# Store-completion waits between the retention/pool mixer and the second feed-forward block, plus a wait around the per-layer gain reload

A Trainium2 kernel in raw Bass, reviewed for correctness before it was run.

## The reference

~~~python
import jax, jax.numpy as jnp
from jax import lax
import numpy as np
D_MODEL = 1024
BATCH = 1
SEQ = 256
DEPTH = 2
DEC_BATCH = 8
DEC_SEQ = 4
PAST_LEN = 2048
PAGE_SIZE = 128
N_RET_HEADS = 8
RET_QK_DIM = 64
RET_V_DIM = D_MODEL // N_RET_HEADS
RET_CHUNK = 128
ROPE_BASE = 10000.0
QK_W = N_RET_HEADS * RET_QK_DIM
V_W = N_RET_HEADS * RET_V_DIM
POOL_WINDOWS = (2, 4, 8, 16)
N_POOL_GROUPS = 4
POOL_IN = D_MODEL // 2
POOL_GROUP_IN = POOL_IN // N_POOL_GROUPS
POOL_GROUP_OUT = D_MODEL // N_POOL_GROUPS
POOL_BUF = 15
D_IN = 2 * QK_W + 2 * V_W + POOL_IN + 2 * D_MODEL
D_FF = ((8 * D_MODEL // 3 + 127) // 128) * 128
EPS = 1e-6
kernel_name = 'hybrid_retention_pool_macaron_step'
def _rmsnorm(x, g):
    xf = x.astype(jnp.float32)
    y = xf * lax.rsqrt(jnp.mean(xf * xf, axis=-1, keepdims=True) + EPS)
    return (y * g.astype(jnp.float32)).astype(x.dtype)
def _swiglu(h, w_in, w_out):
    a = h @ w_in
    gate, up = jnp.split(a, 2, axis=-1)
    return (jax.nn.silu(gate) * up) @ w_out
def _rotate(x, pos):
    half = x.shape[-1] // 2
    inv = jnp.power(jnp.float32(ROPE_BASE), -jnp.linspace(0.0, 1.0, half, dtype=jnp.float32))
    ang = pos[:, None] * inv[None, :]
    cos = jnp.cos(ang)[None, :, None, :]
    sin = jnp.sin(ang)[None, :, None, :]
    x1, x2 = x[..., :half], x[..., half:]
    return jnp.concatenate([x1 * cos - x2 * sin, x1 * sin + x2 * cos], axis=-1)
def _log_gamma():
    return jnp.log1p(-jnp.exp2(-5.0 - jnp.arange(N_RET_HEADS, dtype=jnp.float32)))
def _retention(q, k, v, s0, chunk):
    B, T, H, _ = q.shape
    n = T // chunk
    lg = _log_gamma()
    i = jnp.arange(chunk, dtype=jnp.float32)
    dist = i[:, None] - i[None, :]
    dmask = jnp.where(dist[None] >= 0, jnp.exp(lg[:, None, None] * jnp.maximum(dist, 0.0)[None]), 0.0)
    xi = jnp.exp(lg[:, None] * (i[None, :] + 1.0))
    wk = jnp.exp(lg[:, None] * (chunk - 1.0 - i[None, :]))
    g_c = jnp.exp(lg * chunk)
    def to_chunks(a):
        return a.reshape(B, n, chunk, H, a.shape[-1]).transpose(1, 0, 3, 2, 4)
    def step(s, qkv):
        qc, kc, vc = qkv
        sc = jnp.einsum('bhik,bhjk->bhij', qc, kc) * dmask[None]
        o = (jnp.einsum('bhij,bhjv->bhiv', sc, vc)
             + jnp.einsum('bhik,bhkv->bhiv', qc, s) * xi[None, :, :, None])
        s = s * g_c[None, :, None, None] + jnp.einsum('bhjk,bhjv->bhkv', kc * wk[None, :, :, None], vc)
        return s, o
    s, o = lax.scan(step, s0, (to_chunks(q), to_chunks(k), to_chunks(v)))
    o = o.transpose(1, 0, 3, 2, 4).reshape(B, T, H, v.shape[-1])
    return o, s
def _pool_branch(u, buf, pos0, w_pool, scale):
    B, T, _ = u.shape
    ext = jnp.concatenate([buf.astype(u.dtype), u], axis=1)
    cs = jnp.cumsum(ext.astype(jnp.float32), axis=1)
    cs = jnp.pad(cs, ((0, 0), (1, 0), (0, 0)))
    end = cs[:, POOL_BUF + 1:]
    pos = pos0 + jnp.arange(T, dtype=jnp.int32)
    means = []
    for g, w in enumerate(POOL_WINDOWS):
        sl = slice(g * POOL_GROUP_IN, (g + 1) * POOL_GROUP_IN)
        start = cs[:, POOL_BUF + 1 - w: POOL_BUF + 1 - w + T, sl]
        cnt = jnp.minimum(pos + 1, w).astype(jnp.float32)[None, :, None]
        means.append((end[..., sl] - start) / cnt)
    mean = jnp.concatenate(means, axis=-1)
    d = (mean - u.astype(jnp.float32)).astype(u.dtype).reshape(B, T, N_POOL_GROUPS, POOL_GROUP_IN)
    y = jnp.einsum('btgc,gcd->btgd', d, w_pool).reshape(B, T, D_MODEL) * scale
    return y, ext[:, -POOL_BUF:]
def _mixer(h, s0, buf0, pos0, chunk, w_in, w_pool, pool_scale, w_out):
    B, T, _ = h.shape
    z = h @ w_in
    idx = [QK_W, 2 * QK_W, 2 * QK_W + V_W, 2 * QK_W + 2 * V_W,
           2 * QK_W + 2 * V_W + POOL_IN, 2 * QK_W + 2 * V_W + POOL_IN + D_MODEL]
    q, k, v, g_ret, u, gate_a, gate_b = jnp.split(z, idx, axis=-1)
    pos = (pos0 + jnp.arange(T, dtype=jnp.int32)).astype(jnp.float32)
    q = _rotate(q.astype(jnp.float32).reshape(B, T, N_RET_HEADS, RET_QK_DIM), pos)
    k = _rotate(k.astype(jnp.float32).reshape(B, T, N_RET_HEADS, RET_QK_DIM), pos) * (RET_QK_DIM ** -0.5)
    v = v.astype(jnp.float32).reshape(B, T, N_RET_HEADS, RET_V_DIM)
    o, s_new = _retention(q, k, v, s0.astype(jnp.float32), chunk)
    o = o * lax.rsqrt(jnp.mean(o * o, axis=-1, keepdims=True) + EPS)
    ret = (o.reshape(B, T, V_W) * jax.nn.silu(g_ret.astype(jnp.float32))).astype(h.dtype)
    pool, buf_new = _pool_branch(u, buf0, pos0, w_pool, pool_scale)
    merged = jax.nn.sigmoid(gate_a) * ret + jax.nn.sigmoid(gate_b) * pool
    return merged @ w_out, s_new.astype(h.dtype), buf_new
def _trunk(x, ret0, pool0, pos0, chunk, norm_ffn1, w_ffn1_in, w_ffn1_out, norm_mix, w_in, w_pool,
           pool_scale, w_out, norm_ffn2, w_ffn2_in, w_ffn2_out, norm_final):
    ret_states, pool_states = [], []
    for l in range(DEPTH):
        x = x + 0.5 * _swiglu(_rmsnorm(x, norm_ffn1[l]), w_ffn1_in[l], w_ffn1_out[l])
        m, s_new, b_new = _mixer(_rmsnorm(x, norm_mix[l]), ret0[l], pool0[l], pos0, chunk,
                                 w_in[l], w_pool[l], pool_scale[l], w_out[l])
        x = x + m
        x = x + 0.5 * _swiglu(_rmsnorm(x, norm_ffn2[l]), w_ffn2_in[l], w_ffn2_out[l])
        ret_states.append(s_new)
        pool_states.append(b_new)
    return _rmsnorm(x, norm_final), jnp.stack(ret_states), jnp.stack(pool_states)
def setup_inputs(seed: int = 0) -> dict:
    key = jax.random.key(seed)
    ks = jax.random.split(key, 20)
    f32 = jnp.float32
    nrm = lambda k, shape, s: jax.random.normal(k, shape, f32) * s
    return {
        'x_prompt': nrm(ks[0], (BATCH, SEQ, D_MODEL), 1.0),
        'x_sample': nrm(ks[1], (DEC_BATCH, DEC_SEQ, D_MODEL), 1.0),
        'state_ret': nrm(ks[2], (DEPTH, DEC_BATCH, N_RET_HEADS, RET_QK_DIM, RET_V_DIM), 0.5),
        'state_pool': nrm(ks[3], (DEPTH, DEC_BATCH, POOL_BUF, POOL_IN), 1.0),
        'norm_ffn1': 1.0 + nrm(ks[4], (DEPTH, D_MODEL), 0.02),
        'w_ffn1_in': nrm(ks[5], (DEPTH, D_MODEL, 2 * D_FF), D_MODEL ** -0.5),
        'w_ffn1_out': nrm(ks[6], (DEPTH, D_FF, D_MODEL), D_FF ** -0.5),
        'norm_mix': 1.0 + nrm(ks[7], (DEPTH, D_MODEL), 0.02),
        'w_in': nrm(ks[8], (DEPTH, D_MODEL, D_IN), D_MODEL ** -0.5),
        'w_pool': nrm(ks[9], (DEPTH, N_POOL_GROUPS, POOL_GROUP_IN, POOL_GROUP_OUT), POOL_GROUP_IN ** -0.5),
        'pool_scale': 1.0 + nrm(ks[10], (DEPTH, D_MODEL), 0.02),
        'w_out': nrm(ks[11], (DEPTH, D_MODEL, D_MODEL), D_MODEL ** -0.5),
        'norm_ffn2': 1.0 + nrm(ks[12], (DEPTH, D_MODEL), 0.02),
        'w_ffn2_in': nrm(ks[13], (DEPTH, D_MODEL, 2 * D_FF), D_MODEL ** -0.5),
        'w_ffn2_out': nrm(ks[14], (DEPTH, D_FF, D_MODEL), D_FF ** -0.5),
        'norm_final': 1.0 + nrm(ks[15], (D_MODEL,), 0.02),
    }
def reference(x_prompt, x_sample, state_ret, state_pool, norm_ffn1, w_ffn1_in, w_ffn1_out, norm_mix,
              w_in, w_pool, pool_scale, w_out, norm_ffn2, w_ffn2_in, w_ffn2_out, norm_final):
    T_p = x_prompt.shape[1]
    T_s = x_sample.shape[1]
    B_p = x_prompt.shape[0]
    chunk_p = RET_CHUNK if T_p % RET_CHUNK == 0 else T_p
    ret0_p = jnp.zeros((DEPTH, B_p, N_RET_HEADS, RET_QK_DIM, RET_V_DIM), x_prompt.dtype)
    pool0_p = jnp.zeros((DEPTH, B_p, POOL_BUF, POOL_IN), x_prompt.dtype)
    y_prompt, state_ret_prompt, state_pool_prompt = _trunk(
        x_prompt, ret0_p, pool0_p, 0, chunk_p, norm_ffn1, w_ffn1_in, w_ffn1_out, norm_mix, w_in,
        w_pool, pool_scale, w_out, norm_ffn2, w_ffn2_in, w_ffn2_out, norm_final)
    y_sample, state_ret_sample, state_pool_sample = _trunk(
        x_sample, state_ret, state_pool, PAST_LEN, T_s, norm_ffn1, w_ffn1_in, w_ffn1_out, norm_mix,
        w_in, w_pool, pool_scale, w_out, norm_ffn2, w_ffn2_in, w_ffn2_out, norm_final)
    return (y_prompt, y_sample, state_ret_prompt, state_ret_sample, state_pool_prompt, state_pool_sample)
_drawn_inputs = setup_inputs
def setup_inputs(seed=0):
    import zlib
    import numpy as np
    out = dict(_drawn_inputs(seed))
    spreads = {}
    factors = {'norm_ffn1': 4.168, 'pool_scale': 21.839, 'norm_ffn2': 5.736, 'norm_final': 8.139}
    for name, (base, spread) in spreads.items():
        noise = np.random.default_rng([zlib.crc32(name.encode()), seed]).standard_normal(out[name].shape)
        drawn = base * np.exp(spread * noise) if base else spread * noise
        out[name] = __import__('jax').numpy.asarray(drawn.astype(out[name].dtype))
    for name, factor in factors.items():
        out[name] = (out[name] * factor).astype(out[name].dtype)
    return out
~~~

## The kernel before

This version failed with a data race:

~~~text
RaceCondition: Single-core race (core 0)
WRITE(hl) without proper synchronization with prior op READ(z) that updates prow_out to 16, but this WRITE only waited on prow_out >= 0. The prior op is SDMA packets on HWDGE queue of Activation (qActDynamicHW) engines 0,1,2,3,4,5,6,7,8,9,10,11,12,13,14 (#39 on engine 0).
Prior Instruction I-4251 : ACT DMACopy out=[dt.float32@out_state_pool_prompt_set:R[Activation_tmp_4249][[512, 15], [1, 512]], R64[Activation_bcreg1_lo:Activation_bcreg1_hi]] in=[dt.float32@z_set+93312:[[1152, 15], [1, 512]], R64[Activation_bcreg1_lo:Activation_bcreg1_hi]] queue=qActDynamicHW mode=Copy oob_is_err=True cce_op=AluOpType.bypass single_packet=False ant_dge_precooked=True  update:S[prow_out]+=16
Current Instruction I-5753 : DVE TensorTensor out=[dt.float32r@hl_set:R[DVE_tmp_5760][[6336, 128], [1, 288]]] in=[dt.float32@fh1_set:[[288, 128], [1, 288]], dt.float32@hh_set:R[DVE_tmp_5758][[6336, 128], [1, 288]]] op=AluOpType.subtract  update:S[hl_done]++1
~~~

Parts that the change does not touch are left out, as marked.

~~~python
from contextlib import ExitStack
import concourse.bass as bass
from concourse import mybir
F32 = mybir.dt.float32
F32R = mybir.dt.float32r
ALU = mybir.AluOpType
ACT = mybir.ActivationFunctionType
P = 128
def plan(shapes):
    class G:
        pass
    g = G()
    _, g.SEQ, g.D = shapes["x_prompt"]
    g.NB, g.NS, _ = shapes["x_sample"]
    g.L, _, g.H, g.DK, g.DV = shapes["state_ret"]
    g.BUF, g.PIN = shapes["state_pool"][2:]
    g.FF = shapes["w_ffn1_out"][1]
    g.NG = shapes["w_pool"][1]
    g.KD = g.D // P
    g.KF = g.FF // P
    g.TS = g.NB * g.NS
    g.T = g.SEQ + g.TS
# ... lines 23 to 60 left out
def decoder_step(nc, g, a, o):
    T, TS, SEQ, KD, KF, NB, NS, NG, QH, BUF = g.T, g.TS, g.SEQ, g.KD, g.KF, g.NB, g.NS, g.NG, g.QH, g.BUF
    ctx = ExitStack()
    with ctx:
        def sem(name):
            return ctx.enter_context(nc.semaphore(name))
        def sb(name, shape, dt=F32, stack=ctx):
            return stack.enter_context(nc.sbuf_tensor(name, shape, dt))
# ... lines 69 to 78 left out
        NVEC = 4 * g.L + 1
# ... lines 80 to 122 left out
        PR = P - TS - BUF
        prow = z[:, :, :].rearrange("p n t -> p (n t)")[:, 0:g.PIN]
        HALF_IN = 16 * (2 + NB)
        W_STEPS = 1 + NG * (NG + 1) // 2 + 3 * NG
        def samples(row):
            return row[:, g.PSEG:g.EXT].rearrange("p (b r) -> p b r", r=g.SEG)
        big = [ctx.enter_context(nc.psum_tensor(f"acc{k}", [P, 512], F32)) for k in range(4)]
        msc = [None] * 4 + [ctx.enter_context(nc.psum_tensor(f"misc{k}", [P, 512], F32)) for k in range(4, 8)]
# ... lines 131 to 140 left out
        x_turned, x_start, vec_turned, vec_done, gl_done = (
            sem(n) for n in ("x_turned", "x_start", "vec_turned", "vec_done", "gl_done"))
        x_done, xh_done, xl_done = sem("x_done"), sem("xh_done"), sem("xl_done")
        sq_done, ssq_done = sem("sq_done"), sem("ssq_done")
        mean_done, rms_done, r_done = sem("mean_done"), sem("rms_done"), sem("r_done")
        gate_done, up_done, silu_done, h_done, hh_done, hl_done = (
            sem(n) for n in ("gate_done", "up_done", "silu_done", "h_done", "hh_done", "hl_done"))
        hist_in, hist_turned, hist_done, zu_done, ext_done, w_step, d_tmp, d_done = (
            sem(n) for n in ("hist_in", "hist_turned", "hist_done", "zu_done", "ext_done", "w_step", "d_tmp", "d_done"))
        pool_done, pq_done, prow_turned, prow_done, prow_out = (
            sem(n) for n in ("pool_done", "pq_done", "prow_turned", "prow_done", "prow_out"))
        half_in, z_done, swap_done, rsin_done, rcos_done, rot_done = (
            sem(n) for n in ("half_in", "z_done", "swap_done", "rsin_done", "rcos_done", "rot_done"))
# ... lines 154 to 158 left out
        snew_done, so_done, pnew_done, sp_done = (sem(n) for n in ("snew_done", "so_done", "pnew_done", "sp_done"))
        so_out = [sem(f"so_out{k}") for k in range(2)]
        sp_out = sem("sp_out")
        sig_done, sg_done, normed, gated_g, gated_a, gated_b, merged, mh_done, ml_done = (
            sem(n) for n in ("sig_done", "sg_done", "normed", "gated_g", "gated_a", "gated_b", "merged", "mh_done",
# ... lines 164 to 167 left out
        ROWS = [(c, P) for c in range(g.CH)] + [(g.CH, TS)]
        @block.sync
        def _(eng):
# ... lines 171 to 175 left out
            for l in range(g.L):
                eng.dma_start(o["state_pool_sample"][l, :, 0:BUF - NS, :], a["state_pool"][l, :, NS:BUF, :])\
                   .then_inc(old_rows, 16)
            def load(l, s, p, src_a, dst_a, src_b, dst_b):
                eng.wait_ge(lo_done, 2 * (l * g.SLOTS + s) + 2)
                eng.dma_start(dst_a, src_a).then_inc(raw_landed[p], 16)
                eng.dma_start(dst_b, src_b).then_inc(raw_landed[p], 16)
            def load_two(l, s, p, w, ca, cb):
                rows = w.rearrange("(k p) c -> p k c", p=P)
                dst = raw[p][:, 0:g.UK].rearrange("p (k t c) -> p k t c", t=2, c=P)
                load(l, s, p, rows[:, :, bass.ds(ca, P)], dst[:, :, 0, :], rows[:, :, bass.ds(cb, P)], dst[:, :, 1, :])
            def load_one(l, s, p, w, c):
                rows = w.rearrange("(k p) c -> p k c", p=P)
                dst = raw[p][:, 0:g.UF].rearrange("p (k c) -> p k c", c=P)
                h = KF // 2
                load(l, s, p, rows[:, 0:h, bass.ds(c, P)], dst[:, 0:h, :], rows[:, h:KF, bass.ds(c, P)], dst[:, h:KF, :])
            def ffn(l, s0, w_in, w_out):
                with eng.Fori(0, KF // 2) as i:
                    for p in range(2):
                        load_two(l, s0 + 2 * i + p, p, w_in[l], (2 * i + p) * P, g.FF + (2 * i + p) * P)
                with eng.Fori(0, KD // 2) as i:
                    for p in range(2):
                        load_one(l, s0 + KF + 2 * i + p, p, w_out[l], (2 * i + p) * P)
            with eng.Fori(0, g.L) as l:
                ffn(l, g.S_F1I, a["w_ffn1_in"], a["w_ffn1_out"])
                w = a["w_in"][l]
                for n in range(NG // 2):
                    load_two(l, g.S_U + n, n % 2, w, g.C_U + 2 * n * P, g.C_U + (2 * n + 1) * P)
                with eng.Fori(0, 2) as i:
                    for n in range(2):
                        load_two(l, g.S_Q + 10 * i + n, n, w, g.C_Q + (2 * i + n) * P, g.C_K + (2 * i + n) * P)
                    for n, c in enumerate((g.C_V, g.C_G, g.C_GA, g.C_GB)):
                        for m in range(2):
                            col = c + (4 * i + 2 * m) * P
                            load_two(l, g.S_Q + 10 * i + 2 + 2 * n + m, m, w, col, col + P)
                with eng.Fori(0, KD // 4) as i:
                    for p in range(2):
                        load_two(l, g.S_WO + 2 * i + p, p, a["w_out"][l], (4 * i + 2 * p) * P, (4 * i + 2 * p + 1) * P)
                ffn(l, g.S_F2I, a["w_ffn2_in"], a["w_ffn2_out"])
            for c, n in ROWS:
                eng.wait_ge(y_evac, len(ROWS) + c + 1)
                dst = o["y_prompt"][0, c * P:(c + 1) * P, :] if c < g.CH else o["y_sample"].rearrange("b s d -> (b s) d")
                eng.dma_start(dst, tok[0:n, c, :]).then_inc(y_out, 16)
            eng.wait_ge(y_out, 16 * len(ROWS))
            eng.wait_ge(old_rows, 16 * g.L)
            eng.wait_ge(prow_out, 32 * g.L)
            for k in range(2):
                eng.wait_ge(so_out[k], 2 * 16 * 2 * 2 * g.L)
            eng.wait_ge(sp_out, 16 * 2 * g.L)
        PAIRS = g.SLOTS // 2
        HALF = g.SLOT // 2
        U_F1I, U_F1O, U_U, U_Q, U_WO, U_F2I, U_F2O = (
            n // 2 for n in (g.S_F1I, g.S_F1O, g.S_U, g.S_Q, g.S_WO, g.S_F2I, g.S_F2O))
        X_L = 3 * KD
        def number(l, u, p):
            return l * g.SLOTS + 2 * u + p
        def done(l, u, p, half=1):
            return 2 * number(l, u, p) + half + 1 + 4
        @block.tensor
        def _(eng):
            def half_slot(l, u, p, half, tiles, depth, xhi, xlo, ready):
                h = depth // 2
                eng.wait_ge(lo_done, 2 * number(l, u, p) + half + 1 + 4)
                for k in range(half * h, half * h + h):
                    ready(k)
                    for t in range(tiles):
                        at = half * HALF + ((k - half * h) * tiles + t) * P
                        w = slice(at, at + P)
                        acc = big[2 * p + t][:, 0:T]
                        eng.matmul(acc, whi[p][:, w], xhi[:, k, :], start=(k == 0), stop=False)
                        eng.matmul(acc, whi[p][:, w], xlo[:, k, :], start=False, stop=False)
                        mm = eng.matmul(acc, wlo[p][:, w], xhi[:, k, :], start=False, stop=(k == depth - 1))
                mm.then_inc(half_used, 1)
            def slot(l, u, p, tiles, depth, xhi, xlo, ready):
                for half in range(2):
                    half_slot(l, u, p, half, tiles, depth, xhi, xlo, ready)
            def x_ready(l, made):
                return lambda k: eng.wait_ge(xl_done, l * X_L + made + k + 1)
            def always(k):
                pass
            def mean(n):
                eng.wait_ge(ssq_done, 9 * n)
                eng.matmul(msc[5][:, 0:T], C("mean_d"), ssq[:, :], start=True, stop=True).then_inc(mean_done, 1)
            def ffn(l, f, u_in, u_out, made, n, free0):
                def pair(i, first):
                    for p in range(2):
                        if first:
                            eng.wait_ge(x_done, free0[p])
                        else:
                            eng.wait_ge(up_done, f * KF + 2 * i + p - 1)
                        slot(l, u_in + i, p, 2, KD, xh, xl, x_ready(l, made) if first and p == 0 else always)
                        if first and p == 0:
                            mean(n)
                pair(0, True)
                with eng.Fori(1, KF // 2) as i:
                    pair(i, False)
                def pair_out(i, first):
                    for p in range(2):
                        if first:
                            eng.wait_ge(up_done, f * KF + KF - 1 + p)
                        else:
                            eng.wait_ge(x_done, l * X_L + made + 2 * i + p - 1)
                        def h_ready(k):
                            if k in (0, KF - 2, KF - 1):
# ... lines 280 to 297 left out
            with eng.Fori(0, g.L) as l:
                ffn(l, 2 * l, U_F1I, U_F1O, 0, 3 * l + 1, (l * X_L, l * X_L))
                for p in range(2):
                    eng.wait_ge(x_done, l * X_L + KD - 1 + p)
                    slot(l, U_U, p, 2, KD, xh, xl, x_ready(l, KD) if p == 0 else always)
                    if p == 0:
# ... lines 304 to 410 left out
                                eng.wait_ge(osq_done, Q4 + 1 + h)
                                omean(h, msc[2 + h])
                            for h in range(2):
                                eng.wait_ge(ksm_done, Q4 + 1 + h)
                                state(h, msc[6 + h])
                        if n == 8:
                            for h in range(2, 4):
                                eng.wait_ge(ksm_done, Q4 + 1 + h)
                                eng.wait_ge(so_done, Q4 + h - 1)
                                state(h, msc[4 + h])
                            eng.wait_ge(orms_done, Q4 + 3)
                            state_prompt(msc[4])
                    for n in range(10):
                        p = n % 2
                        if n < 2:
                            eng.wait_ge(zu_done, NG * l + 2 * (n + 1))
                        eng.wait_ge(z_done, 5 * Q4 + 2 * n)
                        slot(l, U_Q + 5 * i + n // 2, p, 2, KD, xh, xl, always)
                        misc(n)
                for s in range(KD // 2):
                    if s < 2:
                        eng.wait_ge(z_done, 40 * (l + 1) + 2 * s)
                    else:
                        eng.wait_ge(x_done, l * X_L + KD + 2 * (s - 1))
                    slot(l, U_WO + s // 2, s % 2, 2, KD, mh, ml,
                         (lambda k: eng.wait_ge(ml_done, KD * l + k + 1)) if s == 0 else always)
                    if s == 0:
                        eng.wait_ge(sp_done, 2 * (l + 1))
                        for n in range(NG):
                            t = eng.transpose(msc[4][:, n * P:(n + 1) * P], zu[:, n, T - P:T], C("ident"))
                        t.then_inc(prow_turned, 1)
                ffn(l, 2 * l + 1, U_F2I, U_F2O, 2 * KD, 3 * l + 3,
                    (l * X_L + 2 * KD - 2, l * X_L + 2 * KD))
            mean(3 * g.L + 1)
            for m in range(KD):
                eng.wait_ge(y_done, m + 1)
                for c, n in ROWS:
                    t = eng.transpose(ybank[2 * c + m // 4][0:n, (m % 4) * P:(m % 4 + 1) * P],
                                      x[:, m, c * P:c * P + n], C("ident"))
                t.then_inc(y_turned, 1)
        def split_size(n):
            return {2: g.UK, 1: g.UF}[n] // 2
        def both_ends(eng, n, body):
            body(0, True, False)
            with eng.Fori(1, n - 1) as i:
                body(i, False, False)
            body(n - 1, False, True)
        @block.scalar
        def _(eng):
            def hi(l, u, p, half, tiles):
                n = split_size(tiles)
                if half == 0:
                    eng.wait_ge(raw_landed[p], 32 * (l * PAIRS + u + 1))
                eng.wait_ge(half_used, 2 * number(l, u, p) + half + 1)
                s = slice(half * HALF, half * HALF + n)
                eng.activation(whi[p][:, s], raw[p][:, half * n:(half + 1) * n], ACT.Copy).then_inc(hi_done, 1)
            def ahead(l, u, p, tiles):
                if tiles:
                    for half in range(2):
                        hi(l, u + 1, p, half, tiles)
            def root(n):
                eng.wait_ge(mean_done, n)
                eng.wait_ge(r_done, n - 1)
                eng.activation(rb[:, :], msc[5][:, 0:T], ACT.Sqrt, bias=C("eps")).then_inc(rms_done, 1)
            def gained(l, made, m, gain):
                eng.wait_ge(x_done, l * X_L + made + m + 1)
                eng.activation(xh[:, m, :], x[:, m, :], ACT.Copy, scale=gl[:, bass.ds(gain * KD + m, 1)])\
                   .then_inc(xh_done, 1)
            def ffn(l, f, u_in, u_out, made, n, gain, after):
                def pair(i, first, last):
                    for p in range(2):
                        j = f * KF + 2 * i + p
                        ahead(l, u_in + i, p, 1 if last else 2)
                        if first and p == 0:
                            root(n)
                        eng.wait_ge(gate_done, j + 1)
                        eng.activation(fs[p][:, :], fa[p][:, :], ACT.Silu).then_inc(silu_done, 1)
                        eng.wait_ge(h_done, j + 1)
                        eng.activation(hh[:, 2 * i + p, :], fh[p][:, :], ACT.Copy).then_inc(hh_done, 1)
                both_ends(eng, KF // 2, pair)
                def pair_out(i, first, last):
                    for p in range(2):
                        ahead(l, u_out + i, p, after if last else 1)
                        gained(l, made, 2 * i + p, gain)
                both_ends(eng, KD // 2, pair_out)
            eng.wait_ge(vec_done, 1)
            for m in range(KD):
                eng.wait_ge(x_start, m + 1)
                eng.activation(xh[:, m, :], x[:, m, :], ACT.Copy, scale=vecT[:, m:m + 1]).then_inc(xh_done, 1)
            with eng.Fori(0, g.L) as l:
                for p in range(2):
                    for half in range(2):
                        hi(l, 0, p, half, 2)
                eng.wait_ge(gl_done, l + 1)
                ffn(l, 2 * l, U_F1I, U_F1O, 0, 3 * l + 1, 1, 2)
# ... lines 506 to 521 left out
                with eng.Fori(0, 2) as i:
# ... lines 523 to 566 left out
                    def state_store(h):
                        eng.wait_ge(so_done, Q4 + h + 1)
                        for b2 in range(2):
                            eng.dma_start(o["state_ret_sample"][l].rearrange("(b two) h k v -> two k h b v", two=2)
                                          [b2, :, 4 * i + h], so[h % 2][b2 * g.DK:(b2 + 1) * g.DK, :, :])\
                               .then_inc(so_out[h % 2], 16)
                    def upper(h):
                        eng.wait_ge(merged, Q4 + h + 1)
                        eng.activation(mh[:, 4 * i + h, :], oh[:, h, :], ACT.Copy).then_inc(mh_done, 1)
                    for n in range(10):
# ... lines 577 to 597 left out
                            for h in range(2):
                                o_out(h, msc[4 + h])
                            for h in range(2, 4):
                                sigmoid_g(h)
                        if n == 6:
                            for t in (12, 13):
                                sigmoid(t)
                            for h in range(2, 4):
                                o_out(h, msc[4 + h])
                            for h in range(2):
                                o_root(h, msc[4 + h])
                        if n == 7:
                            for h in range(2, 4):
                                o_root(h, msc[2 + h])
                            for h in range(2):
                                state_store(h)
                            for t in (14, 15):
                                sigmoid(t)
                        if n == 8:
                            for t in (16, 17):
                                sigmoid(t)
                            eng.wait_ge(pnew_done, half_no + 1)
                            eng.wait_ge(sp_out, 16 * half_no)
                            eng.activation(sp[:, :, :], msc[4][0:g.DK, :].rearrange("p (h v) -> p h v", v=P), ACT.Copy)\
                               .then_inc(sp_done, 1)
                            eng.wait_ge(sp_done, half_no + 1)
                            eng.dma_start(o["state_ret_prompt"][l, 0, bass.ds(QH * i, QH)].rearrange("h k v -> k h v"),
                                          sp[:, :, :]).then_inc(sp_out, 16)
                            for h in range(2, 4):
                                state_store(h)
                        if n == 9:
                            for h in range(2):
                                upper(h)
                            for t in (18, 19):
                                sigmoid(t)
                            for h in range(2, 4):
                                upper(h)
                for s in range(KD // 2):
                    ahead(l, U_WO + s // 2, s % 2, 2)
                    for m in range(2 * s, 2 * s + 2):
                        gained(l, KD, m, 2)
                    if s == 0:
                        eng.wait_ge(prow_turned, l + 1)
                        eng.activation(prow, msc[4][:, 0:g.PIN], ACT.Copy).then_inc(prow_done, 1)
                        eng.wait_ge(prow_done, l + 1)
                        eng.dma_start(o["state_pool_prompt"][l, 0], prow[PR:PR + BUF, :]).then_inc(prow_out, 16)
                        eng.dma_start(o["state_pool_sample"][l, :, BUF - NS:BUF, :], prow[PR + BUF:P, :]).then_inc(prow_out, 16)
                ffn(l, 2 * l + 1, U_F2I, U_F2O, 2 * KD, 3 * l + 3, 4, None)
            root(3 * g.L + 1)
            for e, (c, n) in enumerate([(c, n) for _ in range(2) for c, n in ROWS]):
                half = e // len(ROWS)
                eng.wait_ge(y_turned, KD // 2 * (half + 1))
                w = g.D // 2
                eng.activation(tok[0:n, c, half * w:(half + 1) * w], ybank[2 * c + half][0:n, 0:w], ACT.Copy)\
                   .then_inc(y_evac, 1)
        @block.vector
        def _(eng):
            def lo(l, u, p, half, tiles):
                n = split_size(tiles)
                eng.wait_ge(hi_done, 2 * number(l, u, p) + half + 1)
                s = slice(half * HALF, half * HALF + n)
                eng.tensor_tensor(wlo[p][:, s], raw[p][:, half * n:(half + 1) * n], whi[p][:, s].bitcast(F32), ALU.subtract).then_inc(lo_done, 1)
            def ahead(l, u, p, half, tiles):
                if tiles:
                    lo(l, u + 1, p, half, tiles)
            def invert(n):
                eng.wait_ge(rms_done, n)
                eng.reciprocal(rb[:, :], rb[:, :]).then_inc(r_done, 1)
            def lower_x(l, made, m, gain):
                eng.wait_ge(xh_done, l * X_L + KD + made + m + 1)
                eng.scalar_tensor_tensor(xl[:, m, :], x[:, m, :], gl[:, bass.ds(gain * KD + m, 1)],
                                         xh[:, m, :].bitcast(F32), ALU.mult, ALU.subtract).then_inc(xl_done, 1)
            def ffn(l, f, u_in, u_out, made, n, gain, after):
                def lower_h(j, p):
                    eng.wait_ge(hh_done, f * KF + j + 1)
                    eng.tensor_tensor(hl[:, j, :], fh[p][:, :], hh[:, j, :].bitcast(F32), ALU.subtract).then_inc(hl_done, 1)
                def pair(i, first, last):
                    for p in range(2):
                        j = 2 * i + p
                        ahead(l, u_in + i, p, 0, 1 if last else 2)
                        if first and p == 0:
                            invert(n)
                            eng.wait_ge(r_done, n)
                        else:
                            lower_h(j - 1, 1 - p)
                        eng.wait_ge(half_used, done(l, u_in + i, p))
                        eng.tensor_tensor(fa[p][:, :], big[2 * p][:, 0:T], rb[:, :], ALU.mult).then_inc(gate_done, 1)
                        eng.tensor_tensor(fb[p][:, :], big[2 * p + 1][:, 0:T], rb[:, :], ALU.mult).then_inc(up_done, 1)
                        ahead(l, u_in + i, p, 1, 1 if last else 2)
                        eng.wait_ge(silu_done, f * KF + j + 1)
                        eng.wait_ge(up_done, f * KF + j + 1)
                        eng.tensor_tensor(fh[p][:, :], fs[p][:, :], fb[p][:, :], ALU.mult).then_inc(h_done, 1)
                both_ends(eng, KF // 2, pair)
                lower_h(KF - 1, 1)
                def pair_out(i, first, last):
                    for p in range(2):
                        m = 2 * i + p
                        for half in range(2):
                            ahead(l, u_out + i, p, half, after if last else 1)
                        eng.wait_ge(half_used, done(l, u_out + i, p))
                        eng.scalar_tensor_tensor(x[:, m, :], big[2 * p][:, 0:T], 0.5, x[:, m, :], ALU.mult, ALU.add)\
                           .then_inc(x_done, 1)
                        lower_x(l, made, m, gain)
                both_ends(eng, KD // 2, pair_out)
            eng.sem_inc(lo_done, 4)
            eng.sem_inc(z_done, 2)
            eng.wait_ge(vec_turned, 1)
            eng.tensor_copy(vecT[:, :], msc[7][:, 0:NVEC * KD]).then_inc(vec_done, 1)
            eng.wait_ge(vec_done, 1)
            for m in range(KD):
                eng.wait_ge(x_turned, m + 1)
                eng.tensor_copy(x[:, m, :], big[m % 4][:, 0:T]).then_inc(x_start, 1)
                eng.wait_ge(xh_done, m + 1)
                eng.scalar_tensor_tensor(xl[:, m, :], x[:, m, :], vecT[:, m:m + 1], xh[:, m, :].bitcast(F32),
                                         ALU.mult, ALU.subtract).then_inc(xl_done, 1)
            with eng.Fori(0, g.L) as l:
                eng.tensor_copy(gl[:, :], vecT[:, bass.ds(l * 4 * KD, 5 * KD)]).then_inc(gl_done, 1)
                for p in range(2):
                    for half in range(2):
                        lo(l, 0, p, half, 2)
                eng.wait_ge(gl_done, l + 1)
                ffn(l, 2 * l, U_F1I, U_F1O, 0, 3 * l + 1, 1, 2)
                for p in range(2):
                    ahead(l, U_U, p, 0, 2)
                    if p == 0:
                        invert(3 * l + 2)
                        eng.wait_ge(r_done, 3 * l + 2)
                    eng.wait_ge(half_used, done(l, U_U, p))
                    for t in range(2):
                        eng.tensor_tensor(zu[:, 2 * p + t, :], big[2 * p + t][:, 0:T], rb[:, :], ALU.mult)\
                           .then_inc(zu_done, 1)
                    ahead(l, U_U, p, 1, 2)
                with eng.Fori(0, 2) as i:
                    half_no = 2 * l + i
                    Q4 = 4 * half_no
                    def mask(name, h, n):
                        s = g.Q[name].start + h * n
                        return qc[:, s:s + n]
                    def cosine(n):
                        eng.wait_ge(z_done, 5 * Q4 + 2 + n + 1)
                        eng.tensor_tensor(rot[:, n, :], z[:, n, :], C("cosk" if n % 2 else "cosq"), ALU.mult)\
                           .then_inc(rcos_done, 1)
                    def rotate(n, bank):
                        eng.wait_ge(swap_done, Q4 + n + 1)
                        eng.wait_ge(rcos_done, Q4 + n + 1)
                        eng.tensor_tensor(z[:, n, :], bank[:, 0:T], C("sink" if n % 2 else "sinq"), ALU.mult)\
                           .then_inc(rsin_done, 1)
                        eng.wait_ge(rsin_done, Q4 + n + 1)
                        eng.tensor_tensor(rot[:, n, :], rot[:, n, :], z[:, n, :], ALU.add).then_inc(rot_done, 1)
                    def decayed(h, bank):
                        eng.wait_ge(scores_done, Q4 + h + 1)
                        m = mask("mask", h, SEQ)
                        eng.tensor_tensor(sc[h][:, 0:SEQ], bank[:, 0:SEQ], m, ALU.mult).then_inc(sc_step, 1)
                        eng.tensor_tensor(sc[h][:, SEQ:SEQ + P], bank[:, SEQ:SEQ + P], m[:, 0:P], ALU.mult).then_inc(sc_step, 1)
                        eng.tensor_tensor(scs[h][:, :], bank[0:TS, SEQ + P:SEQ + P + TS], mask("smask", h, TS)[0:TS, :],
                                          ALU.mult).then_inc(sc_step, 1)
                        eng.tensor_tensor(q2[h][:, :], bank[:, SEQ + P + TS:SEQ + P + 2 * TS], mask("qmask", h, TS),
                                          ALU.mult).then_inc(scores_evac, 1)
                    def k_out(t, bank):
                        eng.wait_ge(k_turned, 2 * half_no + t + 1)
                        wk = Q("wk").rearrange("p (c h) -> p c h", h=QH)[:, :, 2 * t:2 * t + 2]
                        for c in range(g.CH):
                            ins = eng.tensor_tensor(
                                kt[:, c, 2 * t:2 * t + 2, :],
# ... lines 762 to 767 left out
                    def new_state(h, bank):
                        eng.wait_ge(snew_done, Q4 + h + 1)
                        eng.wait_ge(so_out[h % 2], 32 * (2 * half_no + h // 2))
                        eng.scalar_tensor_tensor(so[h % 2][:, :, :], st[:, :, h, :], mask("decay", h, 1),
                                                 bank[:, :].rearrange("p (b v) -> p b v", v=P), ALU.mult, ALU.add)\
# ... lines 773 to 777 left out
                    def ring_free(n):
                        if n < 4:
                            eng.wait_ge(prow_out, 32 * l)
                            eng.wait_ge(gated_b, Q4)
                        elif n < 8:
# ... lines 783 to 794 left out
                            ring_free(2 * n + t)
                            eng.tensor_tensor(z[:, (2 * n + t) % 4, :], big[2 * p + t][:, 0:T], rb[:, :], ALU.mult)\
                               .then_inc(z_done, 1)
                        ahead(l, u, p, 1, 2)
                        if n < 2:
                            for t in range(2 * n, 2 * n + 2):
                                cosine(t)
                        if n == 1:
                            for t in range(2):
                                rotate(t, msc[4 + t])
                        if n == 2:
                            for t in range(2, 4):
                                rotate(t, msc[2 + t])
                        if n == 3:
                            eng.wait_ge(half_in, HALF_IN * (half_no + 1))
                            for h in range(2):
                                decayed(h, msc[4 + h])
                        if n == 4:
                            for h in range(2, 4):
                                decayed(h, msc[2 + h])
                        if n == 5:
                            for t in range(2):
                                k_out(t, msc[6 + t])
                        if n == 6:
                            for h in range(2):
                                invert_o(h)
                        if n == 7:
                            for h in range(2):
                                new_state(h, msc[6 + h])
                            for h in range(2, 4):
                                invert_o(h)
                        if n == 8:
                            for h in range(2, 4):
                                new_state(h, msc[4 + h])
                        if n == 9:
                            for h in range(4):
                                lower(h)
                for s in range(KD // 2):
                    u, p = U_WO + s // 2, s % 2
                    ahead(l, u, p, 0, 2)
                    eng.wait_ge(half_used, done(l, u, p))
                    for t in range(2):
                        eng.tensor_tensor(x[:, 2 * s + t, :], big[2 * p + t][:, 0:T], x[:, 2 * s + t, :], ALU.add)\
                           .then_inc(x_done, 1)
                    ahead(l, u, p, 1, 2)
                    for t in range(2):
                        lower_x(l, KD, 2 * s + t, 2)
                ffn(l, 2 * l + 1, U_F2I, U_F2O, 2 * KD, 3 * l + 3, 4, None)
            invert(3 * g.L + 1)
            eng.wait_ge(r_done, 3 * g.L + 1)
            for m in range(KD):
                eng.scalar_tensor_tensor(x[:, m, :], x[:, m, :], gl[:, 4 * KD + m:4 * KD + m + 1], rb[:, :],
                                         ALU.mult, ALU.mult).then_inc(y_done, 1)
        @block.gpsimd
        def _(eng):
            def squares(n, m, s, value):
                eng.wait_ge(s, value)
                eng.wait_ge(ssq_done, 9 * n + m + 1)
                eng.tensor_tensor(sqt[:, :], x[:, m, :], x[:, m, :], ALU.mult).then_inc(sq_done, 1)
                eng.wait_ge(sq_done, KD * n + m + 1)
                eng.tensor_tensor(ssq[:, :], ssq[:, :], sqt[:, :], ALU.add).then_inc(ssq_done, 1)
            def clear(n):
                eng.wait_ge(mean_done, n)
                eng.tensor_tensor(ssq[:, :], C("cosq"), C("cosq"), ALU.subtract).then_inc(ssq_done, 1)
            eng.wait_ge(const_in, 16)
            clear(0)
            for m in range(KD):
                squares(0, m, x_start, m + 1)
            with eng.Fori(0, g.L) as l:
                clear(3 * l + 1)
                with eng.Fori(0, KD) as m:
                    squares(3 * l + 1, m, x_done, l * X_L + m + 1)
                eng.wait_ge(hist_done, NG * (l + 1))
                zero = C("cosq")[:, 0:NG * BUF].rearrange("p (n r) -> p n r", r=BUF)
                eng.tensor_tensor(ext[:, :, 0:BUF], zero, zero, ALU.subtract).then_inc(w_step, 1)
                steps = 1
                for n in range(NG):
                    eng.wait_ge(ext_done, 2 * (NG * l + n + 1))
                    src, w = ext[:, n, :], 1
                    for k in range(n + 1):
                        eng.wait_ge(w_step, W_STEPS * l + steps)
                        dst, e = win[k % 2], 2 * w - 1
                        eng.tensor_tensor(dst[:, e:g.EXT], src[:, e:g.EXT], src[:, e - w:g.EXT - w], ALU.add)\
                           .then_inc(w_step, 1)
                        steps += 1
                        src, w = dst, 2 * w
                    eng.wait_ge(w_step, W_STEPS * l + steps)
                    inv = C("inv")[:, n * 16:(n + 1) * 16]
                    eng.tensor_tensor(dp[:, n, 0:16], src[:, BUF:BUF + 16], inv, ALU.mult).then_inc(w_step, 1)
                    eng.tensor_scalar(dp[:, n, 16:SEQ], src[:, BUF + 16:g.PSEG], 1.0 / w, None, ALU.mult).then_inc(w_step, 1)
                    eng.tensor_scalar(dp[:, n, SEQ:T].rearrange("p (b s) -> p b s", s=NS),
                                      samples(src)[:, :, BUF:g.SEG], 1.0 / w, None, ALU.mult).then_inc(w_step, 1)
                    steps += 3
                    eng.wait_ge(w_step, W_STEPS * l + steps)
                    eng.tensor_tensor(dp[:, n, :], dp[:, n, :], zu[:, n, :], ALU.subtract).then_inc(d_done, 1)
# ... lines 890 to 932 left out
                for n, made in ((3 * l + 2, KD), (3 * l + 3, 2 * KD)):
                    clear(n)
                    with eng.Fori(0, KD) as m:
                        squares(n, m, x_done, l * X_L + made + m + 1)
def _constants(g):
    import numpy as np
    f = np.float32
    PAST_LEN, ROPE_BASE, EPS = 2048, 10000.0, 1e-6
    POOL_WINDOWS = (2, 4, 8, 16)
# ... lines 942 to 953 left out
    pos = np.concatenate([np.arange(g.SEQ), np.tile(PAST_LEN + np.arange(g.NS), g.NB)]).astype(f)
# ... lines 955 to 986 left out
def kernel(**inputs):
# ... lines 988 to 1004 left out
    a = {n: nc.dram_tensor("in_" + n, v.shape, F32, kind="ExternalInput").ap() for n, v in arrays.items()}
    o = {n: nc.dram_tensor("out_" + n, s, F32, kind="ExternalOutput").ap() for n, s in outs.items()}
# ... lines 1007 to 1010 left out
~~~

## The change

The feed-forward buffers share SBUF with mixer buffers whose contents are still being stored to DRAM when the second feed-forward block starts. A helper, `mixer_stored`, makes ScalarE and VectorE wait until the layer's pool rows, prompt state and sample states have been stored before either engine writes those buffers. VectorE also waits for its last gain-scaled subtraction before it reloads `gl` for the next layer. The final waits on the sync engine are rewritten in the same form, with the same totals.

~~~diff
--- before.py
+++ after.py
@@ -219,10 +219,10 @@
             eng.wait_ge(y_out, 16 * len(ROWS))
             eng.wait_ge(old_rows, 16 * g.L)
             eng.wait_ge(prow_out, 32 * g.L)
             for k in range(2):
-                eng.wait_ge(so_out[k], 2 * 16 * 2 * 2 * g.L)
-            eng.wait_ge(sp_out, 16 * 2 * g.L)
+                eng.wait_ge(so_out[k], 2 * 2 * 32 * g.L)
+            eng.wait_ge(sp_out, 32 * g.L)
         PAIRS = g.SLOTS // 2
         HALF = g.SLOT // 2
         U_F1I, U_F1O, U_U, U_Q, U_WO, U_F2I, U_F2O = (
             n // 2 for n in (g.S_F1I, g.S_F1O, g.S_U, g.S_Q, g.S_WO, g.S_F2I, g.S_F2O))
@@ -454,8 +454,13 @@
             body(0, True, False)
             with eng.Fori(1, n - 1) as i:
                 body(i, False, False)
             body(n - 1, False, True)
+        def mixer_stored(eng, l):
+            eng.wait_ge(prow_out, 32 * (l + 1))
+            eng.wait_ge(sp_out, 32 * (l + 1))
+            for k in range(2):
+                eng.wait_ge(so_out[k], 2 * 2 * 32 * (l + 1))
         @block.scalar
         def _(eng):
             def hi(l, u, p, half, tiles):
                 n = split_size(tiles)
@@ -641,8 +646,9 @@
                         eng.activation(prow, msc[4][:, 0:g.PIN], ACT.Copy).then_inc(prow_done, 1)
                         eng.wait_ge(prow_done, l + 1)
                         eng.dma_start(o["state_pool_prompt"][l, 0], prow[PR:PR + BUF, :]).then_inc(prow_out, 16)
                         eng.dma_start(o["state_pool_sample"][l, :, BUF - NS:BUF, :], prow[PR + BUF:P, :]).then_inc(prow_out, 16)
+                mixer_stored(eng, l)
                 ffn(l, 2 * l + 1, U_F2I, U_F2O, 2 * KD, 3 * l + 3, 4, None)
             root(3 * g.L + 1)
             for e, (c, n) in enumerate([(c, n) for _ in range(2) for c, n in ROWS]):
                 half = e // len(ROWS)
@@ -710,8 +716,9 @@
                 eng.wait_ge(xh_done, m + 1)
                 eng.scalar_tensor_tensor(xl[:, m, :], x[:, m, :], vecT[:, m:m + 1], xh[:, m, :].bitcast(F32),
                                          ALU.mult, ALU.subtract).then_inc(xl_done, 1)
             with eng.Fori(0, g.L) as l:
+                eng.wait_ge(xl_done, l * X_L + KD)
                 eng.tensor_copy(gl[:, :], vecT[:, bass.ds(l * 4 * KD, 5 * KD)]).then_inc(gl_done, 1)
                 for p in range(2):
                     for half in range(2):
                         lo(l, 0, p, half, 2)
@@ -838,8 +845,9 @@
                            .then_inc(x_done, 1)
                     ahead(l, u, p, 1, 2)
                     for t in range(2):
                         lower_x(l, KD, 2 * s + t, 2)
+                mixer_stored(eng, l)
                 ffn(l, 2 * l + 1, U_F2I, U_F2O, 2 * KD, 3 * l + 3, 4, None)
             invert(3 * g.L + 1)
             eng.wait_ge(r_done, 3 * g.L + 1)
             for m in range(KD):
~~~

## The check

The check is the build for the chip, then a run in the instruction-level simulator with its race detector on. The run must end, and the outputs must be finite and agree with the reference within bounds. The ways it can end:

A. it passes
B. a data race: two accesses to the same memory (SBUF, PSUM or DRAM) that nothing orders, a PSUM bank conflict among them
C. a semaphore race: a wait that different increments can meet, or an increment or clear that is not ordered with a wait and can change what the wait sees
D. deadlock or hang: instructions wait on each other for ever, whether the build finds the cycle, the simulator stops, or the run times out
E. NaN or inf turns up in an output or on the way
F. wrong values: finite, but they differ from the reference by more than the check allows
G. a read of memory that was never written or still holds another tile's data, or an access out of bounds
H. the build refuses the kernel: no space, an operand or instruction that the hardware rules do not allow, or a check of the builder such as low-precision accumulation
I. the chip stops the program with an error

## The review, before the run

**The reported race.** VectorE writes `hl[:, 0, :]` in the second `ffn` while the `prow` DMA still reads `z`. The only earlier wait was `ring_free`'s `prow_out >= 32 * l`, which is 0 for layer 0. `mixer_stored(eng, l)` now stands before that `ffn` on both writing engines. VectorE writes `hl`, `fa`, `fb` and `fh`; ScalarE writes `hh` and `fs`.

**Counts.** The DMA page of the Trainium skill says that only the full 16 increments of a DMA mean its data has landed, so totals matter.
- `prow_out`: two DMAs per layer give 32. The wait is `32 * (l + 1)`, which needs both.
- `sp_out`: one DMA per half and two halves give 32 per layer. The wait matches.
- `so_out[k]`: each `state_store` issues two DMAs (32). Two heads per half have `h % 2 == k`, and there are two halves, so 128 per layer. `2 * 2 * 32 * (l + 1)` matches.
- Final sync waits: `2*16*2*2*L` and `2*2*32*L` are both 128L; `16*2*L` equals `32*L`.

No later DMA on these semaphores can be issued before the wait passes, so a partial mix of increments cannot meet it.

**Deadlock.** All these DMAs are issued by ScalarE before its own `mixer_stored`. The `prow` pair goes out at `s == 0` of the output projection. VectorE finishes its four projection slots before it waits, so ScalarE's `gained` calls receive their `x_done`. No cycle found.

**The `gl` reload.** `xl_done` gains KD initially and 3·KD per layer. `l * X_L + KD` is 8 for layer 0 and 32 for layer 1, exactly the increments already issued. ScalarE's reads of `gl` are covered because each `lower_x` waits on `xh_done`.

**Other accesses in the shared region before the second `ffn`.**
- PE reads of `mh`, `ml` and `zu`: VectorE waits on `half_used` for later slots. ScalarE waits on `gate_done` and `h_done`, which come after those.
- GpSimd mixer work ends in `merged`. ScalarE's `upper` waits for it, and VectorE's `lower` presumably follows `mh_done`.
- ScalarE's write of `prow` precedes the DMAs now waited for.

**Layer 1 reuse.**
- PE's reads of `hh` and `hl` end before `x_done` reaches `l * X_L + KD`. GpSimd waits for that in `squares` before writing `ext`. VectorE waits on `half_used` before `zu`.
- `so` is guarded by `32 * (2 * half_no + h // 2)`, which is 128 at layer 1, head 0.
- `z` is guarded by `prow_out >= 32 * l`.
- `x`, `xh`, `xl`: `x_done` makes 24 per layer, and `x_ready`, `gained` and `lower_x` all use consistent offsets.
- `rb`: ScalarE's `root` follows `x_done`, which comes after the last VectorE read of `rb`.
- `ssq`: nine increments per norm; `mean(3 * g.L + 1)` waits 9·(3L+1), which is reached.
- `z_done`: the seed of 2 plus 20 per half agrees with `5 * Q4 + 2 * n` and `40 * (l + 1) + 2 * s`.
- `w_step`: 1 + 10 + 12 = 23 per layer, matching `W_STEPS`.

**PSUM.** ScalarE's copy out of `msc[4]` comes before the `xh_done` increments of later tiles. PE waits for these through `xl_done` before it goes far into the second `ffn`. At the tail, `y_done` follows all reads of the accumulators, and the two output halves use different banks.

**Numerics and build.** No arithmetic, shape or dtype changes. Waits with expressions in `l` are already used in these loops, and `mixer_stored` is in scope for both blocks.

**Least trusted place.** The omitted ScalarE parts issue the `hist_in` and `half_in` loads into buffers that may share this region. The failed run stopped in layer 0's second `ffn`, so layer 1's copies of those loads are not known to have run. The visible ordering of ScalarE puts them after `x_done` of the first `ffn`, which would cover them unless something is prefetched earlier.

Chances: A 0.66, B 0.17, C 0.02, D 0.03, E 0.01, F 0.07, G 0.02, H 0.01, I 0.01.

Forecast: A

## The result

The version passed the check.

## Why

**What the two runs decide.** The version before stopped on VectorE's write to `hl` while the first `prow` DMA still read `z`. The message says that the write "only waited on prow_out >= 0". That is the value `ring_free` asks for in layer 0: `eng.wait_ge(prow_out, 32 * l)`. The version after adds `mixer_stored(eng, l)` before the second `ffn` on ScalarE and VectorE, and it passes.

**Why the new wait is enough.** ScalarE issues two `prow` DMAs per layer, so `prow_out` stands at 32 after layer 0 and 64 after layer 1. `32 * (l + 1)` asks for exactly these totals. The Trainium skill's "DMA: Bandwidth & Descriptors" page warns that DMAs in flight on one semaphore can fill each other's counts. Waiting for everything issued so far removes that doubt. A wait of `16 * (l + 1)` could be met by a mix of both transfers, and `32 * l` would be the old value again.

**The other totals.** `sp_out` gains 16 per half, so 32 per layer. `so_out[k]` gains two DMAs of 16 for each of two heads in each of two halves, so 128 per layer. The helper asks for 32 and 128 times `l + 1`. No DMA of the next layer can add early, because ScalarE issues them after its own wait. The rewritten sync waits keep their totals: 128 and 32 per layer.

**Placement.** On VectorE the code order is: the projection loop that raises `x_done`, then `mixer_stored`. On ScalarE it is: `gained`, which waits for `x_done`, then the `prow` DMAs, then `mixer_stored`. Had VectorE's call stood above its projection loop, VectorE would wait for `prow_out` while ScalarE waited in `gained` for VectorE's `x_done`, and neither would move. An `l + 2` in the helper would hang too, since ScalarE would wait for DMAs it issues only later.

**Two copies of the wait.** By the visible code each copy largely covers the other engine. VectorE's first `fa` write follows `invert(n)`, which waits for `rms_done` from ScalarE's `root(n)`. ScalarE's `fs` write waits for `gate_done`, and its `hh` write for `h_done`. Whether one copy alone would satisfy the detector: not run.

**The gain reload.** `eng.wait_ge(xl_done, l * X_L + KD)` asks for 8 in layer 0 and 32 in layer 1. VectorE has made 8 increments before the loop and 24 in each layer, so the last `lower_x` has finished reading `gl` when `tensor_copy` overwrites it. A larger value would make VectorE wait for its own later increment. ScalarE's reads of `gl` end before `xh_done`, which `lower_x` waits for.

**What is not settled.** Only the `prow_out` conflict is shown by a failing run. The earlier run stopped there, so it does not show whether the `sp_out`, `so_out` and `gl` waits were also needed; versions without each were not run. The code that lays out the shared buffers is left out, so the overlap of `hl` and `z` rests on the race message. The margin to the numeric bounds is not shown.

## On a chip

The Trainium skill's "PSUM — Partial Sum Buffer" page says that the chip does not arbitrate when two engines touch one bank and quadrant at the same time, so the ordering must hold under real timings as well as in the simulated run. How closely the chip's float32r copy and its `Sqrt` and `Silu` tables match the simulated numbers is left open; nothing shown here runs this kernel on a chip.

## The review in hindsight

The forecast was right. What decided it was the total for each store semaphore per layer, set against the `l + 1` waits, together with the check that ScalarE issues every one of those DMAs before its own wait.

One detail is wrong: "VectorE writes `hl[:, 0, :]` in the second `ffn`". The race message gives `fh1` as input and a register-held output address. Tile 0 uses `fh[0]` at a fixed address in the peeled first `pair`. The flagged instruction is `lower_h(j - 1, 1 - p)` at `p == 0` inside the `Fori`, where `j - 1` is `2 * i - 1`. With `KF` = 22 the loop runs `i` from 1 to 9, so the tile is odd, between 1 and 17; the message does not say which. The slip did no harm, because the added wait precedes every `hl` write of that `ffn`.

The review noted that the wait stands on both writing engines. It did not note that, by the visible code, the chain through `rms_done` and `gate_done` also puts each engine's first feed-forward buffer write behind the other's wait.

## What to carry to other kernels

When buffers of one phase share memory with buffers of another, count a pending DMA read as a user of the old buffer, and make the next phase's writers wait for its full completion total. A wait written for an earlier reuse may be satisfied too soon: here `32 * l` was 0 in the first layer. Check the total per trip, and check that the engine issuing the DMAs reaches them without needing progress from an engine already stopped at the wait.
